# A change to a kernel

A Trainium2 kernel in Tile. Each change is traced through the code before it is run; then its result is given, and at the end why.

## The inputs

From the reference program:

~~~python
D_MODEL = 1024
BATCH = 1
SEQ = 256
DEPTH = 2
N_MIXERS = 4
HEAD_DIM = 64
N_HEADS = D_MODEL // HEAD_DIM
ROT_DIM = HEAD_DIM // 4
ROPE_THETA = 500000.0
Q_BLOCK = 128
DIL_CONFIGS = ((128, 1), (512, 4), (2048, 16))
N_HEADS_DIL = 8
DIL_GROUP_WIDTH = N_HEADS_DIL * HEAD_DIM
DIL_IN_WIDTH = len(DIL_CONFIGS) * 3 * DIL_GROUP_WIDTH
IDX_HEADS = 8
IDX_DIM = 64
TOPK_TOKENS = 256
DSA_IN_WIDTH = 3 * D_MODEL + IDX_HEADS * IDX_DIM + IDX_DIM + IDX_HEADS
MOBA_BLOCK = 256
MOBA_TOPK = 3
MOBA_Q_CHUNK = 32
D_FF = 4 * D_MODEL
PLE_DIM = 256
EPS = 1e-6
GRID_W = 64
CTX_LEN = 256
ROPE_THETA_2 = 10000.0
N_MOD = 6
MLA_HEADS = 8
MLA_NOPE = 64
MLA_ROPE = 32
MLA_V = 64
MLA_Q_RANK = 384
MLA_KV_RANK = 256
POOL_WINDOWS = (2, 4, 8, 16)
POOL_WIDTH = 512
POOL_GROUP = POOL_WIDTH // len(POOL_WINDOWS)
MIX0_IN = MLA_Q_RANK + MLA_KV_RANK + MLA_ROPE + POOL_WIDTH
MIX0_OUT = MLA_HEADS * MLA_V + POOL_WIDTH
GQA_HEADS = 8
GQA_KV_HEADS = 2
GQA_HEAD_DIM = 128
D_FF_2 = 2816
CONV_W = 3
def setup_inputs(seed=0):
    out = dict(first_inputs(seed))
    for name, value in second_inputs(seed + 1).items():
        if name != "x":
            out[name + "_2"] = value
    return out
def setup_inputs(seed=0):
    import zlib
    import numpy as np
    out = dict(_drawn_inputs(seed))
    spreads = {}
    factors = {'g_ple': 7.303,
     'ctx_2': 2.94,
     'b_mod_2': 2.848,
     'mla_g_q_2': 8.0,
     'mla_g_kv_2': 8.0,
     'pool_scale_2': 6.97,
     'gqa_g_q_2': 8.0,
     'gqa_g_k_2': 8.0,
     'ffn_conv_b_2': 8.0}
    for name, (base, spread) in spreads.items():
        noise = np.random.default_rng([zlib.crc32(name.encode()), seed]).standard_normal(out[name].shape)
        drawn = base * np.exp(spread * noise) if base else spread * noise
        out[name] = __import__('jax').numpy.asarray(drawn.astype(out[name].dtype))
    for name, factor in factors.items():
        out[name] = (out[name] * factor).astype(out[name].dtype)
    return out
~~~

## The kernel

This version passes the check below. Parts that the changes do not touch are left out, as marked.

~~~python
from contextlib import ExitStack
import numpy as np
import concourse.bass as bass
import concourse.tile as tile
from concourse import mybir
from concourse._compat import with_exitstack
F32 = mybir.dt.float32
F32R = mybir.dt.float32r
BF16 = mybir.dt.bfloat16
I32 = mybir.dt.int32
AF = mybir.ActivationFunctionType
ALU = mybir.AluOpType
AX = mybir.AxisListType
PSUM = bass.MemoryType.PSUM
DRAM = bass.MemoryType.DRAM
D = 1024
T = 256
KC = D // 128
FF1 = 4096
FF2 = 2816
NCH = FF2 // 128
EPS = 1e-6
NEG = -1.0e30
POOL_WINDOWS = (2, 4, 8, 16)
PBUFS = 4
FILL = dict(sb1=5.0, sb2=1.25, sb3=0.5, sb_end=6.0, sbd=6.0, sbm=0.8, m0=1.0, mix0=8.5, mix1=8.5, f1c=5.04,
            f1d=8.0, post0=9.6, post1=12.0, dp0=5.6, dp1=8.0, ple0=10.0, ple1=10.0, dl0=3.38, dl1=7.65, dl2=2.4,
            dl3=3.0, dl4=3.82, dl_end=4.0, dlm=1.0, dd=0.0, mp=1.05, ma=1.5, dm=10.2, f2=15.0, f2m=1.5, f2c=1.68,
            pre2=8.5, gq0=0.24, gq1=1.75)
DIL = ((128, 1), (512, 4), (2048, 16))
C_ID, C_NU, C_NO, C_SB, C_D0, C_D1 = 0, 128, 256, 384, 768, 1152
C_IF, C_A, C_C1, C_S1, C_ONE, C_END = 1920, 1928, 1992, 2248, 2376, 2380
def shape_constants():
    p = np.arange(128)
    c = np.zeros((128, C_END), np.float32)
    c[:, C_ID:C_ID + 128] = np.eye(128)
    c[:, C_NU:C_NU + 128] = np.where(p[:, None] >= p[None, :], -1.0, 0.0)
    c[:, C_NO:C_NO + 128] = -1.0
    q = np.arange(T)
    c[:, C_SB:C_SB + 256] = np.where(p[:, None] < q[None, :], 0.0, NEG)
    c[:, C_SB + 256:C_SB + 384] = np.where(p[:, None] < p[None, :], 0.0, NEG)
    for g, (window, dil) in enumerate(DIL):
        for qt, off, n in ((0, C_D0, 128), (1, C_D1, 256)):
            dist = (qt * 128 + p)[:, None] - np.arange(n)[None, :]
            ok = (dist >= 0) & (dist % dil == 0) & (dist // dil <= window // dil)
            c[:, off + g * n:off + (g + 1) * n] = np.where(ok, 0.0, NEG)
    c[:, C_IF:C_IF + 8] = np.float32(500000.0) ** (-np.arange(0, 16, 2, dtype=np.float32) / np.float32(16))
    def axial(rope_dim):
        n = rope_dim // 4
        t = np.arange(T)
        freq = np.float32(10000.0) ** (-np.arange(n, dtype=np.float32) / np.float32(n))
        ang = np.concatenate([(t // 64).astype(np.float32)[:, None] * freq,
                              (t % 64).astype(np.float32)[:, None] * freq], axis=-1).astype(np.float32)
        return np.cos(ang.astype(np.float64)), np.sin(ang.astype(np.float64))
    ca, sa = axial(32)
    cc, sc = axial(128)
    def pack(a):
        return a.reshape(2, 128, -1).transpose(1, 0, 2).reshape(128, -1)
# ... lines 59 to 66 left out
    for g, w in enumerate(POOL_WINDOWS):
        lo = np.clip(t - w // 2, 0, T)
        hi = np.clip(t - w // 2 + w, 0, T)
        s = np.arange(T)[:, None]
        m = ((s >= lo[None, :]) & (s < hi[None, :])) / (hi - lo)[None, :].astype(np.float64)
        pool[g] = m - np.eye(T)
    return {"const_a": c, "const_pool": pool}
def pi_parts(m):
    two_pi = 2.0 * np.pi * m
    parts = []
    rest = two_pi
    for _ in range(2):
        e = np.floor(np.log2(rest))
        step = 2.0 ** (e - 10)
        v = np.floor(rest / step) * step
        parts.append(float(v))
        rest -= v
    parts.append(float(np.float32(rest)))
    return float(np.float32(1.0 / two_pi)), parts
@with_exitstack
def two_block_kernel(ctx: ExitStack, tc: tile.TileContext, a: dict, out: bass.AP, dbg=None):
    nc = tc.nc
    dbg = dbg or {}
    act, vec, gp, pe = nc.scalar, nc.vector, nc.gpsimd, nc.tensor
    const = ctx.enter_context(tc.tile_pool(name="const", bufs=1))
    wsp = ctx.enter_context(tc.tile_pool(name="wsp", bufs=4))
    whp = ctx.enter_context(tc.tile_pool(name="whp", bufs=4))
    mainp = ctx.enter_context(tc.tile_pool(name="mainp", bufs=8))
    tmpp = ctx.enter_context(tc.tile_pool(name="tmpp", bufs=2))
    rowp = ctx.enter_context(tc.tile_pool(name="rowp", bufs=2))
    smallp = ctx.enter_context(tc.tile_pool(name="smallp", bufs=8))
    fillp = ctx.enter_context(tc.tile_pool(name="fillp", bufs=1))
    dramp = ctx.enter_context(tc.tile_pool(name="dramp", bufs=1, space=DRAM))
    accp = ctx.enter_context(tc.tile_pool(name="accp", bufs=2, space=PSUM))
    mmp = ctx.enter_context(tc.tile_pool(name="mmp", bufs=2, space=PSUM))
    fxp = ctx.enter_context(tc.tile_pool(name="fxp", bufs=2, space=PSUM))
    def acc2():
        return accp.tile([128, 1024], F32, tag="acc", name="acc")
    def mm1():
        return mmp.tile([128, 512], F32, tag="mm", name="mm")
    def fx1():
        return fxp.tile([128, 512], F32, tag="fx", name="fx")
    def small(n=1):
        return smallp.tile([128, 16], F32, tag="s", name="s")[:, 0:n]
    def f32(x):
        return x.bitcast(F32)
    def save(name, t):
        if name in dbg:
            nc.sync.dma_start(out=dbg[name].rearrange("(t p) d -> p t d", p=128), in_=t)
    ident = const.tile([128, 128], F32, name="ident")
    ident_b = const.tile([128, 128], BF16, name="ident_b")
    nu = const.tile([128, 128], F32R, name="nu")
    no = const.tile([128, 128], F32R, name="no")
    sbm = const.tile([128, 384], BF16, name="sbm")
    dm0 = const.tile([128, 384], BF16, name="dm0")
    dm1 = const.tile([128, 768], BF16, name="dm1")
    misc = const.tile([128, C_END - C_IF], F32, name="misc")
    neghalf = const.tile([128, 1], F32, name="neghalf")
    halfpi = const.tile([128, 1], F32, name="halfpi")
    rope_c = const.tile([128, 2, 8], F32, name="rope_c")
    rope_s = const.tile([128, 2, 8], F32, name="rope_s")
    cst = const.tile([128, 8, 32], F32, name="cst")
    cvw = [const.tile([128, 88], F32, name=f"cvw{i}") for i in range(2)]
    pscale = const.tile([128, 4], F32, name="pscale")
    def misc_at(o, n):
        return misc[:, o - C_IF:o - C_IF + n]
    ca_t = misc_at(C_A, 32).rearrange("p (t n) -> p t n", t=2)
    sa_t = misc_at(C_A + 32, 32).rearrange("p (t n) -> p t n", t=2)
    cc_t = misc_at(C_C1, 256).rearrange("p (t n) -> p t n", t=2)
    sc_t = misc_at(C_S1, 128).rearrange("p (t n) -> p t n", t=2)
    one_t = misc_at(C_ONE, 4)
    def stage():
        return wsp.tile([128, 1024], F32, tag="ws", name="ws")
    def wload(parts, n):
        st = stage()
        o = 0
        for src, shape in parts:
            w = int(np.prod(shape))
            dst = st[:, o:o + w]
            if len(shape) == 2:
                dst = dst.rearrange("p (x y) -> p x y", x=shape[0])
            nc.sync.dma_start(out=dst, in_=src)
            o += w
        h = whp.tile([128, 1024], F32R, tag="wh", name="wh")
        l = whp.tile([128, 1024], F32R, tag="wl", name="wl")
        for c in range(0, n, 512):
            s = slice(c, min(c + 512, n))
            act.copy(out=h[:, s], in_=st[:, s])
            vec.tensor_sub(out=l[:, s], in0=st[:, s], in1=f32(h[:, s]))
        return h[:, 0:n], l[:, 0:n]
    def rows_of(w, kc0, kn, c0, cn):
        return w[kc0 * 128:(kc0 + kn) * 128, c0:c0 + cn].rearrange("(k p) c -> p k c", p=128)
    def wblock(w, kc0, kn, c0, cn):
        h, l = wload([(rows_of(w, kc0, kn, c0, cn), (kn, cn))], kn * cn)
        return (h.rearrange("p (k c) -> p k c", k=kn), l.rearrange("p (k c) -> p k c", k=kn))
    def mm3(o, lh, ll, rh, rl, start, stop):
        pe.matmul(o, lh, rh, start=start, stop=False)
        pe.matmul(o, lh, rl, start=False, stop=False)
        pe.matmul(o, ll, rh, start=False, stop=stop)
    def put_split(h, l, src):
        act.copy(out=h, in_=src)
        vec.tensor_sub(out=l, in0=src, in1=f32(h))
    def row(src):
        t = rowp.tile([128, 1024], F32, tag="row", name="row")
        n = src.shape[-1]
        nc.sync.dma_start(out=t[:, 0:n], in_=src.partition_broadcast(128))
        return t[:, 0:n]
    def tmp(shape=(128, 1024)):
        n = int(np.prod(shape[1:]))
        return tmpp.tile([128, 1024], F32, tag="t4", name="t4")[:, 0:n]
    def rstd_of(ss, n, w):
        v = small(w)
        vec.tensor_scalar(out=v, in0=ss, scalar1=1.0 / n, scalar2=EPS, op0=ALU.mult, op1=ALU.add)
        r = small(w)
        gp.tensor_tensor(out=r, in0=v, in1=neghalf.to_broadcast([128, w]), op=ALU.pow)
        return r
    def rstd(src, n):
        j = tmpp.tile([128, 1024], BF16, tag="junk", name="junk", bufs=1)
        ss = small()
        act.activation(out=j[:, 0:n], in_=src, func=AF.Square, accum_out=ss)
        return rstd_of(ss, n, 1)
    def flip_group(src, grp, tt, bank):
        th, tl = grp
        cn = th.shape[1]
        ps = bank()
        for j in range(cn):
            pe.transpose(ps[:, j * 128:(j + 1) * 128], src[:, j * 128:(j + 1) * 128], ident)
        pv = ps[:, 0:cn * 128].rearrange("p (c t) -> p c t", c=cn)
        put_split(th[:, :, tt * 128:(tt + 1) * 128], tl[:, :, tt * 128:(tt + 1) * 128], pv)
    def to_T(src, f, tt, bank):
        c0 = 0
        for grp in f.groups:
            w = grp[0].shape[1] * 128
            flip_group(src[:, c0:c0 + w], grp, tt, bank)
            c0 += w
    def norm_one(src, g, shift, f, tt, bank):
        u = tmp()
        if shift is not None:
            vec.tensor_mul(out=u, in0=src, in1=g)
        r = rstd(src, D)
        c0 = 0
        for grp in f.groups:
            w = grp[0].shape[1] * 128
            s = slice(c0, c0 + w)
            if shift is None:
                vec.scalar_tensor_tensor(out=u[:, s], in0=src[:, s], scalar=r, in1=g[:, s], op0=ALU.mult, op1=ALU.mult)
            else:
                vec.scalar_tensor_tensor(out=u[:, s], in0=u[:, s], scalar=r, in1=shift[:, s],
                                         op0=ALU.mult, op1=ALU.add)
            flip_group(u[:, s], grp, tt, bank)
            c0 += w
# ... lines 218 to 233 left out
        def put(self, c, src):
            put_split(self.H[c], self.L[c], src)
    def m4(shape, dt, name):
        return mainp.tile(shape, dt, tag="m4", name=name)
    def c4(shape, dt, name):
        return fillp.tile(shape, dt, tag="c4", name=name, bufs=11)
    def tok_blocks(y, us, blocks, first, last):
        for tt in range(2):
            ts = slice(tt * 128, (tt + 1) * 128)
            for k, ((uh, ul), (bh, bl)) in enumerate(zip(us, blocks)):
                for nh in range(2):
                    s = slice(nh * 512, nh * 512 + 512)
                    mm3(y[tt][:, s], uh[:, ts], ul[:, ts], bh[:, 0, s], bl[:, 0, s],
                        first and k == 0, last and k == len(us) - 1)
    def lin_tok(u, n, w, order=None, y=None):
        y = y or [acc2(), acc2()]
        order = order or list(range(n))
        i = 0
        while i < n:
            m = 2 if i == n - 2 else 1
            kcs = order[i:i + m]
            tok_blocks(y, [(u.H[k], u.L[k]) for k in kcs], [wblock(w, k, 1, 0, 1024) for k in kcs],
                       i == 0, i + m == n)
            i += m
        return y
    queues = {"ctx": [], "mod": [], "main": []}
    credit = {"ctx": 0.0, "mod": 0.0, "main": 0.0}
    open_banks = {"ctx": False, "mod": False, "main": False}
    rival = {"ctx": "mod", "mod": "ctx"}
    ctx_ok = [True]
    dense = [0.0]
    def fill_step(q):
        try:
            w = next(queues[q][0])
            open_banks[q] = w < 0
            credit[q] -= abs(w)
        except StopIteration:
            open_banks[q] = False
            queues[q].pop(0)
            if q == "mod":
                credit[q] = 0.0
    def clean(q):
        while open_banks[q]:
            fill_step(q)
    def fill(n, q="ctx"):
        if q in rival:
            clean(rival[q])
        credit[q] += n
        while credit[q] > 0 and queues[q]:
            fill_step(q)
        if not queues[q]:
            credit[q] = 0.0
    def drain(g, q="ctx"):
        while g in queues[q]:
            fill(1 - credit[q], q)
    def drain_main():
        while queues["main"]:
            fill_step("main")
        credit["main"] = 0.0
    def until_dense(n):
        clean("mod")
        while queues["ctx"] and dense[0] < n:
            fill_step("ctx")
        credit["ctx"] = 0.0
    def work(n):
        if queues["main"]:
            fill(n, "main")
        elif ctx_ok[0]:
            fill(n)
    h = const.tile([128, 2, D], F32, name="h")
    ca = a["const_a"]
    nc.sync.dma_start(out=h[:, 0, :], in_=a["x"][0, 0:128, :])
    nc.sync.dma_start(out=h[:, 1, :], in_=a["x"][0, 128:256, :])
    g_first = row(a["g_mix_pre"][0])
    nc.sync.dma_start(out=ident, in_=ca[:, C_ID:C_ID + 128])
    gp.memset(neghalf, -0.5)
    gp.memset(halfpi, float(np.pi / 2))
    def setup_masks():
        st = stage()
        nc.sync.dma_start(out=st[:, 0:640], in_=ca[:, C_NU:C_NU + 640])
        vec.tensor_copy(out=ident_b, in_=ident)
        vec.tensor_copy(out=nu, in_=st[:, 0:128])
        vec.tensor_copy(out=no, in_=st[:, 128:256])
        vec.tensor_copy(out=sbm, in_=st[:, 256:640])
    def setup_cond():
        cr = tmp((128, 128))
        nc.sync.dma_start(out=cr[0:8, :], in_=a["c_2"].rearrange("b (k p) -> (b k) p", p=128))
        nc.sync.dma_start(out=cr[8:16, :], in_=a["c_ctx_2"].rearrange("(k p) -> k p", p=128))
        ps = fx1()
        pe.transpose(ps[:, 0:16], cr[0:16, :], ident[0:16, 0:16])
        gp.memset(cst, 0.0)
        act.activation(out=cst[:, :, 0:2], in_=ps[:, 0:16].rearrange("p (r k) -> p k r", r=2), func=AF.Silu)
    def setup_later():
        nc.sync.dma_start(out=misc, in_=ca[:, C_IF:C_END])
        pi = smallp.tile([128, 2], I32, name="posi")
        nc.sync.dma_start(out=pi, in_=a["positions"].rearrange("b (t p) -> p (b t)", p=128))
        pf = small(2)
        vec.tensor_copy(out=pf, in_=pi)
        ang = small(16)
        for tt in range(2):
            vec.tensor_scalar(out=ang[:, tt * 8:tt * 8 + 8], in0=misc_at(C_IF, 8), scalar1=pf[:, tt:tt + 1],
                              scalar2=None, op0=ALU.mult)
        magic = 12582912.0
        for m in (1024.0, 1.0):
            inv, parts = pi_parts(m)
            k = small(16)
            vec.tensor_scalar(out=k, in0=ang, scalar1=inv, scalar2=None, op0=ALU.mult)
            vec.tensor_scalar(out=k, in0=k, scalar1=magic, scalar2=None, op0=ALU.add)
            vec.tensor_scalar(out=k, in0=k, scalar1=-magic, scalar2=None, op0=ALU.add)
            for c in parts:
                nxt = small(16)
                vec.scalar_tensor_tensor(out=nxt, in0=k, scalar=-c, in1=ang, op0=ALU.mult, op1=ALU.add)
                ang = nxt
        lim = 3.1415925
        vec.tensor_scalar(out=ang, in0=ang, scalar1=lim, scalar2=-lim, op0=ALU.min, op1=ALU.max)
# ... lines 349 to 352 left out
    def setup_last():
        st = stage()
        nc.sync.dma_start(out=st[:, 0:384], in_=ca[:, C_D0:C_D0 + 384])
        vec.tensor_copy(out=dm0, in_=st[:, 0:384])
        st = stage()
        nc.sync.dma_start(out=st[:, 0:768], in_=ca[:, C_D1:C_D1 + 768])
        vec.tensor_copy(out=dm1, in_=st[:, 0:768])
        for i in range(2):
            cr = tmp((128, 128))
            nc.sync.dma_start(out=cr[0:66, :], in_=a["ffn_conv_w_2"][i].rearrange("j (c p) -> (j c) p", p=128))
            nc.sync.dma_start(out=cr[66:88, :], in_=a["ffn_conv_b_2"][i].rearrange("(c p) -> c p", p=128))
            ps = fx1()
            pe.transpose(ps[:, 0:88], cr[0:88, :], ident[0:88, 0:88])
            vec.tensor_copy(out=cvw[i], in_=ps[:, 0:88])
        cr = tmp((128, 128))
        nc.sync.dma_start(out=cr[0:4, :], in_=a["pool_scale_2"].rearrange("b (c p) -> (b c) p", p=128))
        ps = fx1()
        pe.transpose(ps[:, 0:4], cr[0:4, :], ident[0:4, 0:4])
        vec.tensor_copy(out=pscale, in_=ps[:, 0:4])
    mod = [dramp.tile([2, 6 * D], F32, name=f"mod{i}") for i in range(2)]
    mod_done = set()
    def mod_row(i, r, m):
        assert (i, m // 2) in mod_done
        return row(mod[i][r, m * D:(m + 1) * D])
    def gemv_gen(i, grps):
        w = a["w_mod_2"][i]
        for grp in grps:
            bt = fillp.tile([128, 512], F32, tag="xd", name="gvb", bufs=2)
            gp.memset(bt, 0.0)
            src = a["b_mod_2"][i, grp * 2048:(grp + 1) * 2048].rearrange("(q n) -> q n", q=4)
            for q in range(4):
                nc.sync.dma_start(out=bt[32 * q:32 * q + 2, :], in_=src[q, :].partition_broadcast(2))
            ps = fx1()
            for kc in range(8):
                for hf in range(2):
                    st = stage()
                    c0 = grp * 2048 + hf * 1024
                    nc.sync.dma_start(out=st, in_=w[kc * 128:(kc + 1) * 128, c0:c0 + 1024])
                    for q2 in range(2):
                        q = hf * 2 + q2
                        pe.matmul(ps[32 * q:32 * q + 32, :], cst[:, kc, :], st[:, q2 * 512:(q2 + 1) * 512],
                                  start=kc == 0, stop=kc == 7)
                yield -1.0
            mt = tmp((128, 512))
            vec.scalar_tensor_tensor(out=mt, in0=ps, scalar=one_t[:, grp:grp + 1], in1=bt, op0=ALU.add, op1=ALU.add)
            for q in range(4):
                c0 = grp * 2048 + q * 512
                nc.sync.dma_start(out=mod[i][:, c0:c0 + 512], in_=mt[32 * q:32 * q + 2, :])
            mod_done.add((i, grp))
            yield 0.1
    def post_norm(y, g, tt):
        r = rstd(y, D)
        t = tmp()
        vec.tensor_mul(out=t, in0=y, in1=g)
        vec.scalar_tensor_tensor(out=h[:, tt, :], in0=t, scalar=r, in1=h[:, tt, :], op0=ALU.mult, op1=ALU.add)
    def gated_add(y, g, tt):
        t = tmp()
        vec.tensor_mul(out=t, in0=y, in1=g)
        vec.tensor_add(out=h[:, tt, :], in0=h[:, tt, :], in1=t)
    def stick(u):
        w_in, w_out = a["w_in_sb"][0], a["w_out_sb"][0]
        with tc.tile_pool(name="sb", bufs=2) as p:
            o = Feat(m4, 8, "o", paired=True)
            qkv = {}
            def proj(g):
                qT = p.tile([128, 2, T], F32, tag="qT", name="qT")
                kT = p.tile([128, 2, T], F32, tag="kT", name="kT")
                v = p.tile([128, 2, 256], F32, tag="v", name="v")
                for part, dst in ((0, qT), (1, kT)):
# ... lines 422 to 432 left out
                    if part == 0:
                        act.mul(out=dst, in_=pv, mul=0.125)
                    else:
                        vec.tensor_copy(out=dst, in_=pv)
                    yield 2.6
# ... lines 438 to 450 left out
            def attend(g):
                qT, kT, v = qkv.pop(g)
                zs, parts = [], []
                for j in range(2):
                    z = acc2().rearrange("p (h n) -> p h n", h=2)
                    zs.append(z)
                    for hh in range(2):
                        pe.matmul(z[:, hh, 0:384], ident_b, sbm, start=True, stop=False)
                    for hh in range(2):
                        s = slice(64 * hh, 64 * hh + 64)
# ... lines 461 to 465 left out
                    e = p.tile([128, 2, 384], F32, tag="e", name="e")
# ... lines 467 to 473 left out
                    sh = p.tile([128, 2, 384], F32R, tag="sh", name="sh")
                    sl = p.tile([128, 2, 384], F32R, tag="sl", name="sl")
# ... lines 476 to 480 left out
                for j in range(2):
# ... lines 482 to 489 left out
                    at = p.tile([128, 2, 384], F32, tag="e", name="at")
# ... lines 491 to 493 left out
                    for kt in range(2):
                        for hh in range(2):
                            vv = v[:, kt, (2 * j + hh) * 64:(2 * j + hh + 1) * 64]
                            oo = ps[64 * hh:64 * hh + 64, 0:256] if kt == 0 else ps[64 * hh:64 * hh + 64, 128:256]
                            pe.matmul(oo, vv, at[:, hh, 0:256] if kt == 0 else at[:, hh, 256:384],
                                      start=kt == 0, stop=kt == 1)
                    o.put(2 * g + j, ps[:, 0:256])
                    yield FILL["sb3"]
            for _ in proj(0):
                pass
            setup_masks()
            setup_cond()
            setup_later()
            fill(FILL["m0"], "mod")
            for g in range(4):
                if g < 3:
                    queues["main"].append(proj(g + 1))
                for t in attend(g):
                    work(t)
                    if g < 3:
                        fill(FILL["sbm"], "mod")
                drain_main()
                if g == 2:
                    drain(g_mod0a, "mod")
                    until_dense(FILL["sbd"])
            drain(g_mod0a, "mod")
            clean("ctx")
            setup_last()
            until_dense(FILL["sb_end"])
            y = lin_tok(o, 8, w_out)
        return y
    def ffn1(i, u, before_end):
        w1, w2 = a["w_ff_in"][i], a["w_ff_out"][i]
        G = FF1 // 256
        with tc.tile_pool(name="ff", bufs=2) as p:
            y = [acc2(), acc2()]
            hT = {}
            def up(g):
                blocks = [wblock(w1, b * 4, 4, g * 256, 256) for b in range(2)]
                ps = mm1()
                for c in range(2):
                    for kc in range(8):
                        bh, bl = blocks[kc // 4]
                        s = slice(c * 128, (c + 1) * 128)
                        mm3(ps[:, c * 256:(c + 1) * 256], bh[:, kc % 4, s], bl[:, kc % 4, s],
                            u.H[kc], u.L[kc], kc == 0, kc == 7)
                r = p.tile([128, 512], F32, tag="r", name="r")
                act.activation(out=r, in_=ps, func=AF.Relu)
                vec.tensor_mul(out=r, in0=r, in1=r)
                hh = p.tile([128, 2, T], F32R, tag="hh", name="hh")
                hl = p.tile([128, 2, T], F32R, tag="hl", name="hl")
                put_split(hh, hl, r.rearrange("p (c t) -> p c t", c=2))
                hT[g] = (hh, hl)
            def down(g):
                hh, hl = hT.pop(g)
                us = [(hh[:, c, :], hl[:, c, :]) for c in range(2)]
                if g == G - 1:
                    tok_blocks(y, us, [wblock(w2, 2 * g + c, 1, 0, 1024) for c in range(2)], False, True)
                else:
                    for c in range(2):
                        tok_blocks(y, us[c:c + 1], [wblock(w2, 2 * g + c, 1, 0, 1024)], g == 0 and c == 0, False)
            up(0)
            for g in range(G):
                if g + 1 < G:
                    up(g + 1)
                if i == 1 or g_mod0b in queues["mod"]:
                    fill(1, "mod")
                elif g < G - 3:
                    fill(FILL["f1c"])
                elif g == G - 3:
                    until_dense(FILL["f1d"])
                if g == G - 2:
                    before_end()
                down(g)
        return y
    def ple(i, u, pw):
        y = lin_tok(u, KC, a["w_ple_gate"][i])
        for tt in range(2):
            t = tmp()
            act.activation(out=t, in_=y[tt], func=AF.Sigmoid)
            vec.tensor_mul(out=t, in0=t, in1=pw[:, tt, :])
            vec.tensor_add(out=h[:, tt, :], in0=h[:, tt, :], in1=t)
    def ple_in(i, p):
        pf = Feat(lambda s, d, n: p.tile(s, d, name=n), 2, "pf")
        for tt in range(2):
            t = p.tile([128, 256], F32, tag="pin", name="pin", bufs=2)
            nc.sync.dma_start(out=t, in_=a["p"][i, 0, tt * 128:(tt + 1) * 128, :])
            to_T(t, pf, tt, mm1)
        return pf
    def ple_mm(i, p, pf):
        pw = p.tile([128, 2, D], F32, name="pw")
        for nh in range(2):
            bh, bl = wblock(a["w_ple"][i], 0, 2, nh * 512, 512)
            for tt in range(2):
                ps = mm1()
                for kc in range(2):
                    ts = slice(tt * 128, (tt + 1) * 128)
                    mm3(ps, pf.H[kc][:, ts], pf.L[kc][:, ts], bh[:, kc, :], bl[:, kc, :], kc == 0, kc == 1)
                act.copy(out=pw[:, tt, nh * 512:(nh + 1) * 512], in_=ps)
        return pw
    def softmax(ps, P, scale, hold=None):
        nm = small()
        vec.tensor_reduce(out=nm, in_=ps, axis=AX.X, op=ALU.max, negate=True)
        nb = small()
        vec.tensor_scalar(out=nb, in0=nm, scalar1=scale, scalar2=None, op0=ALU.mult)
        s = small()
        act.activation(out=P, in_=ps, func=AF.Exp, scale=scale, bias=nb, accum_out=s)
        r = small()
        vec.reciprocal(out=r, in_=s)
        vec.tensor_scalar(out=P, in0=P, scalar1=r, scalar2=None, op0=ALU.mult)
    def dilated(u):
        w_in, w_out = a["w_in_dil"][0], a["w_out_dil"][0]
        wv = w_in.rearrange("k (g r n) -> k g r n", g=3, r=3)
        with tc.tile_pool(name="dl", bufs=2) as p:
            o = Feat(m4, 4, "o", paired=True)
            keep = {}
            def proj(qr):
                v = p.tile([128, 2, 3, 128], F32, tag="v", name="v")
                qk = p.tile([128, 3, 512], F32, tag="qk", name="qk")
                for g in range(3):
# ... lines 614 to 625 left out
                    tok = p.tile([128, 2, 4, 64], F32, tag="tok", name="tok")
# ... lines 627 to 632 left out
                    r = [p.tile([128, 2, 4, 8], F32, tag=f"rp{k}", name="rp", bufs=1) for k in range(2)]
# ... lines 634 to 648 left out
            def attend(qr, bank):
                v, qk = keep.pop(qr)
                PT0 = [p.tile([128, 3, 256], F32, tag="PT0", name="PT0") for _ in range(2)]
                PT1 = p.tile([128, 2, 3, 128], F32, tag="PT1", name="PT1", bufs=1)
# ... lines 653 to 661 left out
                for hh in range(2):
                    P = p.tile([128, 768], F32, tag="P", name="P")
# ... lines 664 to 681 left out
                for hh in range(2):
                    P = p.tile([128, 768], F32, tag="P", name="P")
# ... lines 684 to 726 left out
    def acc_pair():
        t = acc2()
        return [t[:, 0:512], t[:, 512:1024]]
    def mm_pair():
        return [mm1(), mm1()]
    def fx_pair():
        return [fx1(), fx1()]
    def fx_half():
        t = fx1()
        return [t[:, 0:256], t[:, 256:512]]
    def lin_part(u, kn, w, c0, cn, pair):
        if pair is fx_pair:
            dense[0] = 6 * kn * cn / 2400.0
            yield 0.0
        ps = pair()
# ... lines 742 to 755 left out
    def rope_pairs(x, nh, npair, c, s, p):
        xv = x.rearrange("p h (n two) -> p h n two", two=2)
        x0, x1 = xv[:, :, :, 0], xv[:, :, :, 1]
        cb = c.unsqueeze(1).to_broadcast([128, nh, npair])
        sb_ = s.unsqueeze(1).to_broadcast([128, nh, npair])
        t = [p.tile([128, nh, npair], F32, tag=f"rq{k}_{nh}", name="rq", bufs=1) for k in range(2)]
        vec.tensor_tensor(out=t[0], in0=x1, in1=sb_, op=ALU.mult)
        vec.tensor_tensor(out=t[1], in0=x0, in1=sb_, op=ALU.mult)
        vec.tensor_tensor(out=x0, in0=x0, in1=cb, op=ALU.mult)
        vec.tensor_tensor(out=x1, in0=x1, in1=cb, op=ALU.mult)
        vec.tensor_tensor(out=x0, in0=x0, in1=t[0], op=ALU.subtract)
        vec.tensor_tensor(out=x1, in0=x1, in1=t[1], op=ALU.add)
    def mla_gen(u, rope, p, alloc, bank, pair, score_pair, res, prev):
        def al(shape, name):
            return alloc(shape, F32, name)
# ... lines 771 to 775 left out
        ps = yield from lin_part(u, KC, mla_w["mix0_w_in"], 0, 384, pair)
# ... lines 777 to 783 left out
        kr = p.tile([128, 2, 32], F32, tag="kr", name="kr", bufs=1)
        ps = yield from lin_part(u, KC, mla_w["mix0_w_in"], 384, 288, pair)
# ... lines 786 to 794 left out
        ps = yield from lin_part(u, KC, mla_w["mix0_w_in"], 672, 512, pair)
# ... lines 796 to 799 left out
        def heads_T(srcs, dst, e):
            for hp in range(0, 4, 2):
                ps1 = bank()
                for hh in range(2):
                    for tt in range(2):
                        o = hh * 256 + tt * 128
                        pe.transpose(ps1[0:96, o:o + 128], srcs[tt][:, hp + hh, :], ident)
                o = dst[:, hp:hp + 2, :].rearrange("p h t -> p (h t)")
                if e is act:
                    act.copy(out=o, in_=ps1[0:96, :])
                else:
                    vec.tensor_copy(out=o, in_=ps1[0:96, :])
        qT = []
        for hf in range(2):
# ... lines 814 to 823 left out
        ps = pair()
# ... lines 825 to 831 left out
        for hf in range(2):
# ... lines 833 to 844 left out
        vec.tensor_copy(out=kT[0][64:96], in_=krb)
        act.copy(out=kT[1][64:96], in_=krb)
        yield 0.5
        ps = yield from lin_part(ck, 2, mla_w["mla_w_uv"], 0, 512, pair)
# ... lines 849 to 854 left out
        st = stage()
# ... lines 856 to 889 left out
    def soft_heads(nh, nk, q, k, v, dv, scale, dst, p, al, bank, score_pair):
        PTs, Ps, pend = {}, {}, []
        def scores(hd):
            sc = score_pair()
            Ps[hd] = []
            for qt in range(2):
                for n in range(nk):
                    pe.matmul(sc[qt][:, n * 256:(n + 1) * 256], q(hd, qt), k(hd, n), start=True, stop=True)
            for qt in range(2):
                P = p.tile([128, 256 * nk], F32, tag="P", name="P", bufs=PBUFS)
                softmax(sc[qt][:, 0:nk * 256], P, scale(hd, qt) if callable(scale) else scale)
                Ps[hd].append(P)
        def flip(hd):
            PT = al([128, 2 * nk, T], "PT")
# ... lines 904 to 914 left out
        def values(hds):
            ps1 = bank()
            for n in range(nk):
                for kt in range(2):
                    for i, hd in enumerate(hds):
                        o = ps1[64 * i:64 * i + 64, 0:256] if dv == 64 else ps1[:, 0:256]
                        pe.matmul(o, v(hd, n, kt), PTs[hd][:, 2 * n + kt, :],
                                  start=n == 0 and kt == 0, stop=n == nk - 1 and kt == 1)
            for hd in hds:
                PTs.pop(hd)
            dst[0].put(dst[1] + (hds[0] // 2 if dv == 64 else hds[0]), ps1[:, 0:256])
# ... lines 926 to 942 left out
    def conv_chunk(i, f, ps, p, hh, hl):
        g, u = ps[:, 0:256], ps[:, 256:512]
        cw = cvw[i]
        t = p.tile([128, T], F32, tag="cv", name="cv", bufs=2)
        act.activation(out=t, in_=g, func=AF.Identity, scale=cw[:, NCH + f:NCH + f + 1],
                       bias=cw[:, 3 * NCH + f:3 * NCH + f + 1])
        vec.scalar_tensor_tensor(out=t[:, 1:T], in0=g[:, 0:T - 1], scalar=cw[:, f:f + 1], in1=t[:, 1:T],
                                 op0=ALU.mult, op1=ALU.add)
        vec.scalar_tensor_tensor(out=t[:, 0:T - 1], in0=g[:, 1:T], scalar=cw[:, 2 * NCH + f:2 * NCH + f + 1],
                                 in1=t[:, 0:T - 1], op0=ALU.mult, op1=ALU.add)
        act.activation(out=t, in_=t, func=AF.Silu)
        vec.tensor_mul(out=t, in0=u, in1=t)
        put_split(hh, hl, t)
    def up_chunk(i, f, u, bank):
        w = a["ffn_w_up_2"][i].rearrange("k (r n) -> k r n", r=2)
        ps = bank()
        blocks = []
        for kb in range(2):
            parts = [(w[(4 * kb + k) * 128:(4 * kb + k + 1) * 128, :, f * 128:(f + 1) * 128], (2, 128))
                     for k in range(4)]
            blocks.append(wload(parts, 1024))
        for r in range(2):
            for kc in range(8):
# ... lines 966 to 970 left out
    def ffn2(i, u):
        w2 = a["ffn_w_down_2"][i]
        with tc.tile_pool(name="f2", bufs=2) as p:
            y = [acc2(), acc2()]
            hT = {}
            def up(f):
                ps = up_chunk(i, f, u, mm1)
                hh = p.tile([128, T], F32R, tag="hh", name="hh", bufs=3)
                hl = p.tile([128, T], F32R, tag="hl", name="hl", bufs=3)
                conv_chunk(i, f, ps, p, hh, hl)
                hT[f] = (hh, hl)
            def down(fs):
                tok_blocks(y, [hT.pop(f) for f in fs], [wblock(w2, f, 1, 0, 1024) for f in fs],
                           fs[0] == 0, fs[-1] == NCH - 1)
            up(0)
            for f in range(NCH):
                if f + 1 < NCH:
                    up(f + 1)
                if i == 0 and g_mod1 in queues["mod"]:
                    fill(1, "mod")
                elif i == 0 and f < NCH - 3:
                    credit["ctx"] += FILL["f2c"]
                    while credit["ctx"] > 0 and not ctx1_ready():
                        fill_step("ctx")
                elif i == 0 and f == NCH - 3:
                    while not ctx1_ready():
                        fill_step("ctx")
                    credit["ctx"] = 0.0
                if f < NCH - 3:
                    down([f])
            down([NCH - 3])
            down([NCH - 2, NCH - 1])
        return y
    def ctx1_ready():
        return "ctx1n" in stage_done and dense[0] > 8
    xc_d = [dramp.tile([T, D], F32, name=f"xc{i}") for i in range(2)]
    ctxk = {}
    stage_done = {}
    def xc_source(k):
        return a["ctx_2"][0] if k == 0 else xc_d[k - 1]
    def ctx_norm(k, i, m):
        g, sft = mod_row(i, 1, m + 1), mod_row(i, 1, m)
        u = Feat(c4, KC, "uc")
        for tt in range(2):
            t = c4([128, D], F32, "xc")
            nc.sync.dma_start(out=t, in_=xc_source(k)[tt * 128:(tt + 1) * 128, :])
            norm_one(t, g, sft, u, tt, fx1)
        return u
    def ctx_gen():
        u = ctx_norm(0, 0, 0)
        yield 4.0
        res = {}
        yield from mla_gen(u, False, fillp, c4, fx1, fx_pair, fx_half, res, None)
        ctxk.update(kT=res["kT"], v=res["v"])
        cat = res.pop("cat")
        stage_done["cat"] = True
        gate = c4([128, D], F32, "gate")
        nc.sync.dma_start(out=gate, in_=mod[0][1, 2 * D:3 * D].partition_broadcast(128))
        for nh in range(2):
            ps = yield from lin_part(cat, 8, mla_w["mix0_w_out"], nh * 512, 512, fx_pair)
            for tt in range(2):
                sl = slice(nh * 512, nh * 512 + 512)
                t = fillp.tile([128, 512], F32, tag="xd", name="xd", bufs=2)
                nc.sync.dma_start(out=t, in_=xc_source(0)[tt * 128:(tt + 1) * 128, sl])
                t2 = tmp((128, 512))
                vec.tensor_mul(out=t2, in0=ps[tt], in1=gate[:, sl])
                vec.tensor_add(out=t2, in0=t2, in1=t)
                nc.sync.dma_start(out=xc_d[0][tt * 128:(tt + 1) * 128, sl], in_=t2)
        u = ctx_norm(1, 0, 3)
        yield 4.0
        f = [c4([128, D], F32, "fsum") for _ in range(2)]
        w2 = a["ffn_w_down_2"][0]
        groups = [(0, 4), (4, 4), (8, 4), (12, 4), (16, 4), (20, 2)]
        for gi, (f0, fn) in enumerate(groups):
            dense[0] = 20.0 if gi + 1 < len(groups) else 5.0
            yield 0.0
            hT = Feat(c4, 4, "hc")
            for k in range(fn):
                ps = up_chunk(0, f0 + k, u, fx1)
                yield -5.2
                conv_chunk(0, f0 + k, ps, fillp, hT.H[k], hT.L[k])
                yield 0.01
            for nh in range(2):
                ps = [fx1(), fx1()]
                for k0 in range(0, fn, 2):
                    bh, bl = wblock(w2, f0 + k0, 2, nh * 512, 512)
                    for k in range(2):
                        for tt in range(2):
                            ts = slice(tt * 128, (tt + 1) * 128)
                            mm3(ps[tt], hT.H[k0 + k][:, ts], hT.L[k0 + k][:, ts], bh[:, k, :], bl[:, k, :],
                                k0 + k == 0, k0 + k == fn - 1)
                    yield -2.6
                for tt in range(2):
                    o = f[tt][:, nh * 512:(nh + 1) * 512]
                    if gi == 0:
                        vec.tensor_copy(out=o, in_=ps[tt])
                    else:
                        vec.tensor_add(out=o, in0=ps[tt], in1=o)
                yield 0.01
        dense[0] = 0.0
        gate = mod_row(0, 1, 5)
        for tt in range(2):
            t = c4([128, D], F32, "xc")
            nc.sync.dma_start(out=t, in_=xc_d[0][tt * 128:(tt + 1) * 128, :])
            vec.tensor_mul(out=f[tt], in0=f[tt], in1=gate)
            vec.tensor_add(out=t, in0=t, in1=f[tt])
            nc.sync.dma_start(out=xc_d[1][tt * 128:(tt + 1) * 128, :], in_=t)
    def gain_row(p, src):
        t = p.tile([128, 128], F32, tag="gr", name="gr", bufs=1)
        nc.sync.dma_start(out=t, in_=src.partition_broadcast(128))
        return t
    def gain_tables(p, grow):
        ct = p.tile([128, 2, 64, 2], F32, tag="gct", name="gct", bufs=2)
        sn = p.tile([128, 2, 64, 2], F32, tag="gsn", name="gsn", bufs=2)
        gv = grow.rearrange("p (n two) -> p n two", two=2)
        for tt in range(2):
            vec.tensor_tensor(out=ct[:, tt].rearrange("p n two -> p (n two)"), in0=cc_t[:, tt, :], in1=grow, op=ALU.mult)
            vec.scalar_tensor_tensor(out=sn[:, tt, :, 0], in0=sc_t[:, tt, :], scalar=-1.0, in1=gv[:, :, 1],
                                     op0=ALU.mult, op1=ALU.mult)
            vec.tensor_tensor(out=sn[:, tt, :, 1], in0=sc_t[:, tt, :], in1=gv[:, :, 0], op=ALU.mult)
        return ct, sn
    def head_rstd(ps, nh, r):
        ss = small(nh)
        j = tmpp.tile([128, 1024], BF16, tag="junk", name="junk", bufs=1)
        for hd in range(nh):
            act.activation(out=j[:, hd * 128:(hd + 1) * 128], in_=ps[:, hd * 128:(hd + 1) * 128], func=AF.Square,
                           accum_out=ss[:, hd:hd + 1])
        return rstd_of(ss, 128, nh)
    def gain_rope(x, ps, nh, tt, tables):
        ct, sn = tables
        pv = ps.rearrange("p (h n two) -> p h n two", h=nh, two=2)
        A = tmp((128, nh * 128)).rearrange("p (h n two) -> p h n two", h=nh, two=2)
        for e in range(2):
            vec.tensor_tensor(out=A[:, :, :, e], in0=pv[:, :, :, 1 - e],
                              in1=sn[:, tt, :, e].unsqueeze(1).to_broadcast([128, nh, 64]), op=ALU.mult)
        flat = ct[:, tt].rearrange("p n two -> p (n two)").unsqueeze(1).to_broadcast([128, nh, 128])
        vec.tensor_tensor(out=x, in0=ps.rearrange("p (h d) -> p h d", h=nh), in1=flat, op=ALU.mult)
        vec.tensor_tensor(out=x, in0=x, in1=A.rearrange("p h n two -> p h (n two)"), op=ALU.add)
# ... lines 1109 to 1114 left out
        ps = yield from lin_part(u, KC, a["gqa_w_in_2"][0], 1024, 512, pair)
# ... lines 1116 to 1131 left out
        vec.tensor_copy(out=kT.rearrange("p h t -> p (h t)"), in_=ps1)
# ... lines 1133 to 1135 left out
    def ctx1_gen():
        u = ctx_norm(2, 1, 0)
        yield 4.0
        stage_done["ctx1n"] = True
        yield from gqa_kv_gen(u, False, fillp, c4, fx1, fx_pair, gctx)
    def gqa(u):
        w_in, w_out = a["gqa_w_in_2"][0], a["gqa_w_out_2"][0]
        with tc.tile_pool(name="gq", bufs=2) as p:
            o = Feat(m4, 8, "o", paired=True)
            lat = {}
            def al(shape, dt, name):
                return p.tile(shape, dt, tag="qt" if name == "gkt" else name, name=name, bufs=2 if name == "PT" else 1)
            qTs, rqs = {}, {}
            q_tables = gain_tables(p, gain_row(p, a["gqa_g_q_2"][0]))
            def proj(hf, pair, bank):
                qt_ = p.tile([128, 2, 4, 128], F32, tag="qt", name="qt", bufs=1)
                qT = p.tile([128, 4, T], F32, tag="qT", name="qT")
                rq = p.tile([128, 2, 4], F32, tag="rq", name="rq")
                ps = yield from lin_part(u, KC, w_in, hf * 512, 512, pair)
                for tt in range(2):
                    r = head_rstd(ps[tt], 4, None)
                    vec.tensor_scalar(out=rq[:, tt, :], in0=r, scalar1=float(128 ** -0.5), scalar2=None, op0=ALU.mult)
                    gain_rope(qt_[:, tt], ps[tt], 4, tt, q_tables)
                yield 0.01
                for tt in range(2):
# ... lines 1161 to 1164 left out
                    yield 0.5
                qTs[hf], rqs[hf] = qT, rq
            drain(g_ctx1)
            g0 = proj(0, acc_pair, mm1)
            kvg = gqa_kv_gen(u, True, p, al, mm1, acc_pair, lat)
            queues["main"].extend([g0, kvg])
            while lat.get("kT") is None:
                fill_step("main")
            drain_main()
            keys = (gctx, lat)
            def attend(hf, score_pair):
                qT, rq = qTs[hf], rqs[hf]
                return soft_heads(
                    4, 2, lambda hd, qt: qT[:, hd, qt * 128:(qt + 1) * 128], lambda hd, n: keys[n]["kT"][:, hf, :],
                    lambda hd, n, kt: keys[n]["v"][:, kt, hf * 128:(hf + 1) * 128], 128,
                    lambda hd, qt: rq[:, qt, hd:hd + 1], (o, hf * 4), p, lambda s, n: al(s, F32, n), mm1, score_pair)
            queues["main"].append(proj(1, fx_pair, fx1))
            fill(FILL["gq1"], "main")
            for w in attend(0, acc_pair):
                work(FILL["gq0"] * w)
            drain_main()
            y = [acc2(), acc2()]
            def out_gen():
                for k in range(4):
                    tok_blocks(y, [(o.H[k], o.L[k])], [wblock(w_out, k, 1, 0, 1024)], k == 0, False)
                    yield 2.6
            queues["main"].append(out_gen())
            for w in attend(1, fx_pair):
                work(FILL["gq0"] * w)
            drain_main()
            for ks in ((4,), (5,), (6, 7)):
                tok_blocks(y, [(o.H[k], o.L[k]) for k in ks], [wblock(w_out, k, 1, 0, 1024) for k in ks],
                           False, ks[-1] == 7)
        return y
    def main_norm(g, shift=None):
        u = Feat(m4, KC, "u")
        for tt in range(2):
            norm_one(h[:, tt, :], g, shift, u, tt, mm1)
        return u
    g_ctx, g_ctx1 = ctx_gen(), ctx1_gen()
    g_mod0a, g_mod0b, g_mod1 = gemv_gen(0, (0, 1)), gemv_gen(0, (2,)), gemv_gen(1, range(3))
    queues["mod"].extend([g_mod0a, g_mod0b, g_mod1])
    queues["ctx"].extend([g_ctx, g_ctx1])
    u = main_norm(g_first)
    for i in range(2):
        y = stick(u) if i == 0 else dilated(u)
        g = row(a["g_mix_post"][i])
        for tt in range(2):
            post_norm(y[tt], g, tt)
        save(f"h{i}a", h)
        u = main_norm(row(a["g_ffn_pre"][i]))
        fill(FILL[f"mix{i}"])
        with tc.tile_pool(name="pl", bufs=1) as p:
            pf = []
            y = ffn1(i, u, lambda: pf.append(ple_in(i, p)))
            pw = ple_mm(i, p, pf[0])
            g = row(a["g_ffn_post"][i])
            for tt in range(2):
                post_norm(y[tt], g, tt)
            save(f"h{i}b", h)
            u = main_norm(row(a["g_ple"][i]))
            fill(FILL[f"post{i}"])
            until_dense(FILL[f"dp{i}"])
            ple(i, u, pw)
        save(f"h{i}c", h)
        if i == 0:
            u = main_norm(row(a["g_mix_pre"][1]))
            fill(FILL["ple0"])
    u = main_norm(mod_row(0, 0, 1), mod_row(0, 0, 0))
    fill(FILL["ple1"])
    while "kT" not in ctxk:
        fill(1)
    with tc.tile_pool(name="ml", bufs=1) as p:
        res = {}
        def lat_alloc(shape, dt, name):
            if name in ("qT", "kT", "cat"):
                return m4(shape, dt, name)
            return p.tile(shape, dt, tag="l4", name=name, bufs=7)
        for w in mla_gen(u, True, p, lat_alloc, mm1, acc_pair, acc_pair, res, ctxk):
            fill(FILL["ma"] * abs(w) if "v" in res else FILL["mp"] * abs(w))
        until_dense(FILL["dm"])
        y = lin_tok(res["cat"], 8, mla_w["mix0_w_out"])
    for i in range(2):
        if i == 1:
            u = main_norm(mod_row(1, 0, 1), mod_row(1, 0, 0))
            fill(FILL["pre2"])
            y = gqa(u)
        g = mod_row(i, 0, 2)
# ... lines 1253 to 1255 left out
        u = main_norm(mod_row(i, 0, 4), mod_row(i, 0, 3))
        fill(FILL["f2"])
        y = ffn2(i, u)
        g = mod_row(i, 0, 5)
# ... lines 1260 to 1263 left out
    for tt in range(2):
        r = rstd(h[:, tt, :], D)
        t = tmp()
        vec.scalar_tensor_tensor(out=t, in0=h[:, tt, :], scalar=r, in1=g, op0=ALU.mult, op1=ALU.mult)
        nc.sync.dma_start(out=out[0, tt * 128:(tt + 1) * 128, :], in_=t)
_INS = ["x", "p", "positions", "w_in_sb", "w_out_sb", "w_in_dil", "w_out_dil", "g_mix_pre", "g_mix_post",
# ... lines 1270 to 1273 left out
def build(inputs, dbg_names=()):
    import concourse.bacc as bacc
    nc = bacc.Bacc("TRN2", target_bir_lowering=False, num_devices=1)
    arrays, aps = {}, {}
    items = {n: np.ascontiguousarray(inputs[n]) for n in _INS}
    items.update(shape_constants())
    for name, v in items.items():
        arrays[f"in_{name}"] = v
        aps[name] = nc.dram_tensor(f"in_{name}", v.shape, mybir.dt.from_np(v.dtype), kind="ExternalInput").ap()
    out = nc.dram_tensor("out_0", (1, T, D), F32, kind="ExternalOutput").ap()
    dbg = {n: nc.dram_tensor("dbg_" + n, (T, D), F32, kind="ExternalOutput").ap() for n in dbg_names}
    with tile.TileContext(nc) as tc:
        two_block_kernel(tc, aps, out, dbg)
    return nc, arrays
def kernel(**inputs):
    from concourse.bass_utils import run_bass_kernel_spmd
    nc, arrays = build(inputs)
    r = run_bass_kernel_spmd(nc, [arrays], core_ids=[0])
    return r.results[0]["out_0"]
~~~

## The check

Each version is built for the chip and then run in the instruction-level simulator with its race detector on. The run must end, and the outputs must be finite and agree with the reference within bounds. A version can fail by a data race, a semaphore race, a deadlock, NaN or inf, wrong values, a read of memory that it has not written, or a refusal by the build. The simulator fills memory that was never written with NaN and refuses most reads of bytes that still belong to an earlier tile. Tile gives a tile its slot at its first write; tiles of one tag take their slots in the order in which the code first writes them, while other ready work may be reordered; a deadlock over slots is found when the kernel is built.

## Change 1, to the kernel above

~~~diff
--- before.py
+++ after.py
@@ -23,7 +23,7 @@
 NEG = -1.0e30
 POOL_WINDOWS = (2, 4, 8, 16)
 PBUFS = 4
-FILL = dict(sb1=5.0, sb2=1.25, sb3=0.5, sb_end=6.0, sbd=6.0, sbm=0.8, m0=1.0, mix0=8.5, mix1=8.5, f1c=5.04,
+FILL = dict(sb1=5.0, sb2=1.25, sb3=0.5, sb_end=6.0, sbd=6.0, sbm=0.8, m0=1.0, mix0=8.5, mix1=8.5, f1c=1.6,
             f1d=8.0, post0=9.6, post1=12.0, dp0=5.6, dp1=8.0, ple0=10.0, ple1=10.0, dl0=3.38, dl1=7.65, dl2=2.4,
             dl3=3.0, dl4=3.82, dl_end=4.0, dlm=1.0, dd=0.0, mp=1.05, ma=1.5, dm=10.2, f2=15.0, f2m=1.5, f2c=1.68,
             pre2=8.5, gq0=0.24, gq1=1.75)
@@ -128,6 +128,7 @@
     cst = const.tile([128, 8, 32], F32, name="cst")
     cvw = [const.tile([128, 88], F32, name=f"cvw{i}") for i in range(2)]
     pscale = const.tile([128, 4], F32, name="pscale")
+    sel = const.tile([128, 32], F32, name="sel")
     def misc_at(o, n):
         return misc[:, o - C_IF:o - C_IF + n]
     ca_t = misc_at(C_A, 32).rearrange("p (t n) -> p t n", t=2)
@@ -308,6 +309,8 @@
     nc.sync.dma_start(out=ident, in_=ca[:, C_ID:C_ID + 128])
     gp.memset(neghalf, -0.5)
     gp.memset(halfpi, float(np.pi / 2))
+    gp.memset(sel, 0.0)
+    gp.memset(sel[:, 0:1], 1.0)
     def setup_masks():
         st = stage()
         nc.sync.dma_start(out=st[:, 0:640], in_=ca[:, C_NU:C_NU + 640])
@@ -400,6 +403,41 @@
                 nc.sync.dma_start(out=mod[i][:, c0:c0 + 512], in_=mt[32 * q:32 * q + 2, :])
             mod_done.add((i, grp))
             yield 0.1
+    def gemv_vec(p, i, grp, nr):
+        w = a["w_mod_2"][i]
+        for half in range(nr):
+            c0 = grp * 2048 + half * 1024
+            acc = p.tile([128, 4, 512], F32, tag="ga", name="ga", bufs=1)
+            for kc in range(8):
+                for hf in range(3 - nr):
+                    st = stage()
+                    c1 = c0 + hf * 1024
+                    nc.sync.dma_start(out=st, in_=w[kc * 128:(kc + 1) * 128, c1:c1 + 1024])
+                    for r in range(nr):
+                        o = acc[:, 2 * (hf + r):2 * (hf + r) + 2, :].rearrange("p q n -> p (q n)")
+                        c = cst[:, kc, r:r + 1]
+                        if kc == 0:
+                            vec.tensor_scalar(out=o, in0=st, scalar1=c, scalar2=None, op0=ALU.mult)
+                        else:
+                            vec.scalar_tensor_tensor(out=o, in0=st, scalar=c, in1=o, op0=ALU.mult, op1=ALU.add)
+                    yield
+            one = one_t[:, grp:grp + 1] if nr == 1 else float(2 * grp + half in (1, 4))
+            bt = fillp.tile([128, 512], F32, tag="xd", name="gvb", bufs=2)
+            gp.memset(bt, 0.0)
+            ps = fx1()
+            mt = tmp((128, 512))
+            for q in range(4):
+                c1 = c0 + (q if nr == 1 else q % 2) * 512
+                nc.sync.dma_start(out=bt[32 * q:32 * q + 1, :], in_=a["b_mod_2"][i:i + 1, c1:c1 + 512])
+            for q in range(4):
+                pe.matmul(ps[32 * q:32 * q + 32, :], sel, acc[:, q, :], start=True, stop=True)
+            vec.scalar_tensor_tensor(out=mt, in0=ps, scalar=one, in1=bt, op0=ALU.add, op1=ALU.add)
+            for q in range(4):
+                c1 = c0 + (q if nr == 1 else q % 2) * 512
+                r = 0 if nr == 1 else q // 2
+                nc.sync.dma_start(out=mod[i][r:r + 1, c1:c1 + 512], in_=mt[32 * q:32 * q + 1, :])
+            yield
+        mod_done.add((i, grp))
     def post_norm(y, g, tt):
         r = rstd(y, D)
         t = tmp()
@@ -552,19 +590,28 @@
                 else:
                     for c in range(2):
                         tok_blocks(y, us[c:c + 1], [wblock(w2, 2 * g + c, 1, 0, 1024)], g == 0 and c == 0, False)
+            def gemvs():
+                for args in (((0, 2, 2), (1, 0, 2)) if i == 0 else ((1, 1, 1), (1, 2, 1))):
+                    yield from gemv_vec(p, *args)
+            gv = gemvs()
             up(0)
             for g in range(G):
                 if g + 1 < G:
                     up(g + 1)
-                if i == 1 or g_mod0b in queues["mod"]:
-                    fill(1, "mod")
+                next(gv, None)
+                if i == 1:
+                    pass
                 elif g < G - 3:
                     fill(FILL["f1c"])
                 elif g == G - 3:
                     until_dense(FILL["f1d"])
                 if g == G - 2:
+                    clean("ctx")
+                    for _ in gv:
+                        pass
                     before_end()
                 down(g)
+                next(gv, None)
         return y
     def ple(i, u, pw):
         y = lin_tok(u, KC, a["w_ple_gate"][i])
@@ -986,9 +1033,7 @@
             for f in range(NCH):
                 if f + 1 < NCH:
                     up(f + 1)
-                if i == 0 and g_mod1 in queues["mod"]:
-                    fill(1, "mod")
-                elif i == 0 and f < NCH - 3:
+                if i == 0 and f < NCH - 3:
                     credit["ctx"] += FILL["f2c"]
                     while credit["ctx"] > 0 and not ctx1_ready():
                         fill_step("ctx")
@@ -1202,8 +1247,8 @@
             norm_one(h[:, tt, :], g, shift, u, tt, mm1)
         return u
     g_ctx, g_ctx1 = ctx_gen(), ctx1_gen()
-    g_mod0a, g_mod0b, g_mod1 = gemv_gen(0, (0, 1)), gemv_gen(0, (2,)), gemv_gen(1, range(3))
-    queues["mod"].extend([g_mod0a, g_mod0b, g_mod1])
+    g_mod0a = gemv_gen(0, (0, 1))
+    queues["mod"].append(g_mod0a)
     queues["ctx"].extend([g_ctx, g_ctx1])
     u = main_norm(g_first)
     for i in range(2):
~~~

### Trace

1. Hunks in order.
 - `FILL`: `f1c` goes from 5.04 to 1.6.
 - New const tile `sel` [128,32] F32, 128 bytes per partition, with two `gp.memset` calls.
 - New generator `gemv_vec`. It uses `ws` stages, new tag `ga` (bufs=1, 8 KiB) in the pool passed in, `xd`, one `fx` bank, `t4`, and DRAM tiles `mod[i]`.
 - `ffn1`: steps `gv` twice per `g`, drops `fill(1, "mod")`, and at `g == G - 2` runs `clean("ctx")` and exhausts `gv`.
 - `ffn2`: drops its mod fill.
 - The mod queue keeps only `g_mod0a`.

2. Do the indices of `gemv_vec` cover everything? With nr=2, `half` is 0,1 and `hf` is 0. Row r writes `acc[:, 2r:2r+2]`, 1024 floats, matching `st`. On output q=0..3, `r = q // 2` and the column is `c0 + (q % 2) * 512`. With nr=1, `hf` is 0,1 and `acc[:, 2hf:2hf+2]` is written; output q goes to `c0 + q*512`, row 0. All four planes are written at kc=0 by `tensor_scalar` before any accumulate reads them. Indices hold.

3. Is the sum right? Each plane holds, per partition, the sum over kc of `st * cst[:, kc, r]`. `sel` has column 0 equal to 1, so the matmul puts the partition sum in row 32q and zeros in the other 31 rows. All 128 rows of `ps` are therefore written before the vector read, and `bt` is zeroed before its DMA. The four start=True matmuls share a bank but write different 32-partition quadrants; the Trainium skill says a first matmul clears bits only over the quadrants it writes. Nothing accumulates across them.

4. The "+1" term: for nr=2, m = 2*grp+half, and `float(m in (1, 4))` adds 1 to the two scale rows. That is (0,2) half 0 → m=4 and (1,0) half 1 → m=1. For nr=1 the old column `one_t[:, grp:grp+1]` is used with the same 32q layout. Its values are filled in unseen lines, but its use matches `gemv_gen`.

5. Which rows does anyone read? `mod_row(0,1,4)`, `(0,1,5)`, `(0,0,4)` and `(0,0,5)` come from (0,2) with both rows. `ctx_norm(2,1,0)` reads `(1,1,0)` and `(1,1,1)`, from (1,0) with both rows. Groups (1,1) and (1,2) have row 0 only, and the readers are `mod_row(1, 0, ...)`. Row 1 there is never read. No unwritten DRAM is reached.

6. Is `mod_done` set in time? For i=0 each args tuple takes 18 yields, so (0,2) is added on call 19, at g=9. `ctx_norm(1,0,3)` comes after both output projections. Context gets 1.6 per g, 14.4 by g=8, after 8.5 from `mix0`; `until_dense(8.0)` at g=13 is set to stop at a 10.24 projection. Between `stick` and that point lie the rest of MLA and 20.48 of projection. An early assert looks improbable, though the hidden yields prevent an exact count.

7. Space. Printed permanent tiles: const 16864, `wsp` 16384, `whp` 32768, `m4` 32768 (at 4096 each), `tmpp` 10240, `rowp` 8192, `smallp` 768, `fillp` about 45056+4096+4096+2048+256. Sum: 173536. `dilated`: 6144+12288+4096+512+6144+3072+6144 = 38400, giving 211936, or 212064 with `sel`, under about 212,800. `ffn1` with `pl`: 12288+8192+14336 = 34816, below `dilated`. The margin is about 0.7 KB with some sizes unseen; on printed lines it fits.

8. Operand legality: `cst[:, kc, r:r+1]` is an SBUF F32 [128,1] scalar. The final vector op has one PSUM input (`ps`) and one SBUF tensor. GpSimd only touches `sel` and `bt`. Matmul F32 into 32-row quadrants is the shape `gemv_gen` had.

9. Slots of `fx`: two banks. The old path went through `fill(1, "mod")`, which did `clean(rival[q])`, closing the context's open banks first. `gemv_vec` calls `fx1()` without that, except after `clean("ctx")` at g=14. Can the context hold both banks then? If it does, the gemv matmul waits; context matmuls on already held banks can be scheduled ahead, so this alone is no cycle. But `ga` has one buffer: the next accumulator waits for that matmul, and each later `st` stays in `ws` until its vector op runs. Four such steps fill the four `ws` slots, and later weight loads are first written after them.

10. i=0: matmuls fall on calls 9 (g=4), 18 (g=8), 27 (g=13) and 36 (after the clean). Context moves 1.6 per g, so a 2.6 step resumes within two g. For call 9, calls 10 and 11 come before the g=5 fill: two stages stuck. A short pair such as `w_uv` (kn=2) closes in time. A pair open over several steps would not. At call 27 `until_dense` follows in the same trip.

11. i=1: `if i == 1: pass`, so context is frozen from `fill(FILL["mix1"])` until g=14. Matmuls fall on call 17 (g=8) and 34 (in the drain). If `mix1` stopped after `yield -2.6` of `ctx_gen`, `ps = [fx1(), fx1()]` holds both banks. Calls 18 to 21 (g=8 to g=10) would then fill `ws`, and the main loads would wait behind them while the context's closing step comes at g=14: a deadlock. If it stopped after `yield -5.2`, only the single `up_chunk` bank is held and the other serves the gemv. If it stopped after 0.01, none is held.

12. Which one? A full group costs 4×5.2 in single-bank steps and 4×2.6 in pair steps, so roughly a third of stopping points are pair stops. The credit path through `dilated` lies in unseen lines, so the state is not decidable here.

13. Slot order of `t4` and `xd`: `mt` is first written after `ps`. With a bank free it passes straight through; a context `t2` that needs `t4` to release its pair would matter only in the projection, which is not open at calls 9 to 27 by step 6.

14. Weighing: values, coverage, operand rules and printed space hold. The riskiest access is `ps = fx1()` at call 17 of the second `ffn1`, with no `clean` before it. It closes only if the stopping point leaves a bank free, which is the likelier case. Forecast: passes, with a slot deadlock as the main alternative.

Verdict before the run: it passes the check (chance of passing: 60 in 100).

### Result

The version deadlocked.

~~~text
DeadlockException: Deadlock detected!
Tile row_9875 (needed by I-9876, InstDMACopy from kernel.py::173) is waiting for a slot of tag 'row' (without tag= or offset=, a tile's tag is its name) of pool 'rowp' (bufs=2); all of that tag's slots are held by row_9476, row_9498.
Tile ga_8610 (needed by I-8613, InstTensorScalarPtr from kernel.py::420) is waiting for a slot of tag 'ga' (without tag= or offset=, a tile's tag is its name) of pool 'ff' (bufs=1); all of that tag's slots are held by ga_7608.
Tile fx_8555 (needed by I-8561, InstMatmult from kernel.py::433) is waiting for a slot of tag 'fx' (without tag= or offset=, a tile's tag is its name) of pool 'fxp' (bufs=2); all of that tag's slots are held by fx_7434, fx_7435.
Tile ws_8807 (needed by I-8808, InstDMACopy from kernel.py::149) is waiting for a slot of tag 'ws' (without tag= or offset=, a tile's tag is its name) of pool 'wsp' (bufs=4); all of that tag's slots are held by ws_8611, ws_8686, ws_8729, ws_8804.
If the tiles on a line above must be live at the same time, raise bufs= for their tag or give some of them another tag.
  line 1335, in kernel: nc, arrays = build(inputs)
  line 1330, in build: with tile.TileContext(nc) as tc:
~~~

## Trying a fix

Step 11 found this: `fx_7434` and `fx_7435` are the context's open pair, `fx_8555` the matmul of call 17, `ga_8610` the accumulator of call 18. Calls 18 to 21 hold `ws_8611`, `ws_8686`, `ws_8729` and `ws_8804`; `ws_8807` is the next weight load, `row_9875` a later waiter.

~~~diff
--- before.py
+++ after.py
@@ -422,4 +422,5 @@
                             vec.scalar_tensor_tensor(out=o, in0=st, scalar=c, in1=o, op0=ALU.mult, op1=ALU.add)
                     yield
+            clean("ctx")
             one = one_t[:, grp:grp + 1] if nr == 1 else float(2 * grp + half in (1, 4))
             bt = fillp.tile([128, 512], F32, tag="xd", name="gvb", bufs=2)
~~~

`clean("ctx")` now emits the steps that finish and read an open pair before each `fx1()` of `gemv_vec`, in both passes of `ffn1`, and before its `xd` and `t4` tiles. No space is added. The cleaning may carry the context into a `mod_row` whose group is missing, but only (0, 2) is at risk, before call 19, where the context is likely still in MLA. Left-out `lin_part` yields are the remaining doubt. Chance of passing: 86 in 100.

The patched version passed the check.

The run confirms that the context's open banks, closed ahead of each `ps = fx1()` of `gemv_vec`, end the deadlock; the patched version was not run on a chip. It cures the fault and gives up only the freedom to leave context banks open across that request, a pair or a single one. `clean("ctx")` in place of `pass` would mend the second `ffn1`. The need in the first was not tested alone, and the try's doubt over `lin_part` rests on left-out lines.

## Why change 1 failed

The check's rule decides the case: tiles of one tag take their slots in code order, so steps that free a bank must not want slots queued behind the one who waits for it. Before the change, `fill(1, "mod")` ran `clean(rival[q])` ahead of every mod step in `ffn1`, and so emitted the context's closing steps before the `fx1()` of `gemv_gen`.

On a chip. The build stops while the instructions are being ordered, so no program exists and nothing reaches a chip.

The trace in hindsight. Steps 9 and 11 found the cycle, down to calls 18 to 21 in the second `ffn1`. The error is in the verdict: step 12 gave a pair stop "roughly a third" and step 14 called a free bank "the likelier case", so an access with no closing line was forecast to pass.

The estimate took only the feed-forward loop of `ctx_gen`. `lin_part(..., fx_pair)` also takes two banks, and nothing printed made the stopping points equally likely. `fill` stops wherever credit runs out, and `open_banks[q] = w < 0` exists because a stop may leave banks held.

The printed evidence was one-sided: the removed `fill(1, "mod")` cleaned first, and the new code cleans only at `g == G - 2`, while call 17 asks for a bank at g=8. Step 11's counts hold, but its "after `yield -2.6`" is too broad. After the last such yield of a pair in the feed-forward loop only vector operations remain, which want no `ws` slot and may be scheduled ahead. In that loop the cycle needs a pair with a weight load still to come.

To carry over. When a change moves work off a queue whose `fill` closes the rival's open banks, look at each new request for a shared PSUM bank for a `clean` ahead of it in code order. If there is none, the rival may hold every bank there, and the step that frees one needs slots that cannot come free until the waiter has run, count it as a deadlock rather than as odds.
